# A change to a kernel

A Trainium2 kernel in Tile for eight cores. Each change is traced through the code before it is run; then its result is given, and at the end why.

## The inputs

From the reference program:

~~~python
D_MODEL = 1024
BATCH = 1
SEQ = 2048
DEPTH = 1
EXPAND = 2
D_INNER = EXPAND * D_MODEL
D_SB = D_INNER // 2
D_SSD = D_INNER - D_SB
SB_HEAD_DIM = 64
SB_HEADS = D_SB // SB_HEAD_DIM
SB_BLOCK = 128
SSD_HEAD_DIM = 64
SSD_HEADS = D_SSD // SSD_HEAD_DIM
SSD_GROUPS = 2
SSD_STATE = 128
SSD_CHUNK = 128
CONV_W = 4
CONV_DIM = D_SSD + 2 * SSD_GROUPS * SSD_STATE
D_IN_PROJ = 4 * D_SB + D_SSD + CONV_DIM + SSD_HEADS
EPS = 1e-6
kernel_name = "hymba_stickbreaking_ssd_layer"
_drawn_inputs = setup_float32
def setup_float32(seed: int = 0) -> dict:
    key = jax.random.key(0)
    ks = jax.random.split(key, 14)
    f32 = jnp.float32
    x = jax.random.normal(ks[0], (BATCH, SEQ, D_MODEL), f32)
    norm_w = 1.0 + 0.02 * jax.random.normal(ks[1], (DEPTH, D_MODEL), f32)
    w_in = jax.random.normal(ks[2], (DEPTH, D_MODEL, D_IN_PROJ), f32) * D_MODEL ** -0.5
    q_norm_w = 1.0 + 0.02 * jax.random.normal(ks[3], (DEPTH, SB_HEAD_DIM), f32)
    k_norm_w = 1.0 + 0.02 * jax.random.normal(ks[4], (DEPTH, SB_HEAD_DIM), f32)
    conv_w = jax.random.normal(ks[5], (DEPTH, CONV_W, CONV_DIM), f32) * CONV_W ** -0.5
    conv_b = 0.01 * jax.random.normal(ks[6], (DEPTH, CONV_DIM), f32)
    u = jax.random.uniform(ks[7], (DEPTH, SSD_HEADS), f32)
    dt0 = jnp.exp(u * (math.log(0.1) - math.log(0.001)) + math.log(0.001))
    dt_bias = dt0 + jnp.log(-jnp.expm1(-dt0))
    A_log = jnp.log(jax.random.uniform(ks[8], (DEPTH, SSD_HEADS), f32, minval=1.0, maxval=16.0))
    D_skip = 1.0 + 0.02 * jax.random.normal(ks[9], (DEPTH, SSD_HEADS), f32)
    sb_norm_w = 1.0 + 0.02 * jax.random.normal(ks[10], (DEPTH, D_SB), f32)
    ssd_norm_w = 1.0 + 0.02 * jax.random.normal(ks[11], (DEPTH, D_SSD), f32)
    w_out = jax.random.normal(ks[12], (DEPTH, D_INNER, D_MODEL), f32) * D_INNER ** -0.5
    return {"x": x, "norm_w": norm_w, "w_in": w_in, "q_norm_w": q_norm_w,
            "k_norm_w": k_norm_w, "conv_w": conv_w, "conv_b": conv_b,
            "dt_bias": dt_bias, "A_log": A_log, "D_skip": D_skip,
            "sb_norm_w": sb_norm_w, "ssd_norm_w": ssd_norm_w, "w_out": w_out}
def setup_float32(seed=0):
    import zlib
    import numpy as np
    out = dict(_drawn_inputs(seed))
    spreads = {}
    factors = {'q_norm_w': 8.0,
     'k_norm_w': 8.0,
     'conv_b': 7.279,
     'D_skip': 7.032,
     'sb_norm_w': 5.843,
     'ssd_norm_w': 5.686}
    for name, (base, spread) in spreads.items():
        noise = np.random.default_rng([zlib.crc32(name.encode()), seed]).standard_normal(out[name].shape)
        drawn = base * np.exp(spread * noise) if base else spread * noise
        out[name] = __import__('jax').numpy.asarray(drawn.astype(out[name].dtype))
    for name, factor in factors.items():
        out[name] = (out[name] * factor).astype(out[name].dtype)
    return out
def setup_inputs():
    return {k: jnp.asarray(v).astype(jnp.bfloat16) for k, v in setup_float32(0).items()}
~~~

## The kernel

This version passes the check below. Parts that the changes do not touch are left out, as marked.

~~~python
from concourse import bass, mybir
F32 = mybir.dt.float32
BF = mybir.dt.bfloat16
AF = mybir.ActivationFunctionType
ALU = mybir.AluOpType
AX = mybir.AxisListType
EPS = 1e-6
NEG = -29952.0
def input_shard_spec():
    return {}
def hi16(ap):
    names = " ".join("abcd"[i] for i in range(len(ap.shape) - 2))
    v = ap.bitcast(BF)
    return v.rearrange(f"p {names} (f two) -> p {names} f two", two=2)[..., 1]
def kernel(tc, ins, outs):
# ... lines 16 to 18 left out
    groups = [list(range(8))]
# ... lines 20 to 22 left out
    def after(inst, prev):
        tc.add_manual_dep(inst.ins, prev.ins.name, NoSync, reason="engine order")
    from itertools import cycle
    stream = cycle(range(4))
    from contextlib import ExitStack
    es = ExitStack()
    with es, nc.allow_non_contiguous_dma(reason="small parameter loads"):
        cst = es.enter_context(tc.tile_pool(name="cst", bufs=1))
        per = es.enter_context(tc.tile_pool(name="per", bufs=1))
        ps = es.enter_context(tc.tile_pool(name="ps", bufs=1, space=PS))
# ... lines 33 to 39 stand in the diff
        xo = st[:, 0]
        nc.sync.dma_start(out=xo[:, 0, :], in_=x[0, bass.ds(pid * 128, 128), :])
        nc.scalar.dma_start(out=xo[:, 1, :], in_=x[0, bass.ds(pid_act * 128 + 1024, 128), :])
        ident = cst.tile([128, 128], BF, name="ident")
        nc.gpsimd.memset(ident[:], 0.0)
        nc.gpsimd.affine_select(out=ident[:], in_=ident[:], compare_op=ALU.not_equal, fill=1.0, base=0, pattern=[[-1, 128]], channel_multiplier=1)
        mhalf = cst.tile([128, 8], F32, name="mhalf")
# ... lines 47 to 49 left out
        W1 = per.tile([128, 8, 386], BF, name="W1", tag="W1", bufs=1)
        W2 = per.tile([128, 8, 256], BF, name="W2", tag="W2", bufs=1)
        W3 = per.tile([128, 8, 192], BF, name="W3", tag="W3", bufs=1)
        grp4 = pid // 4 * 4
        def wload(dst, off):
            n = dst.shape[2]
# ... lines 56 to 61 left out
        for i, nm in enumerate(("dt_bias", "A_log", "D_skip")):
            nc.sync.dma_start(out=hp[:, i, :], in_=ins[nm][0:1, bass.ds(pid * 2, 2)].to_broadcast([128, 2]))
# ... lines 64 to 68 left out
        def rsq(dst, src, scale, n):
            a = nc.gpsimd.tensor_scalar(out=dst, in0=src, scalar1=scale, scalar2=EPS, op0=ALU.mult, op1=ALU.add)
            return a, nc.gpsimd.tensor_tensor(out=dst, in0=dst, in1=mhalf[:, 0:n], op=ALU.pow)
        def late_loads(behind):
            ld = []
            ld.append(wload(W3[:, :, 0:128], pid * 128 + 5120))
            ld.append(wload(W3[:, :, 128:160], pid * 32 + 6144))
            ld.append(wload(W3[:, :, 160:192], pid * 32 + 6400))
            for i, rows, off in ((0, slice(0, 128), pid * 128), (1, slice(0, 32), pid * 32 + 1024), (1, slice(32, 64), pid * 32 + 1280)):
# ... lines 78 to 86 left out
        hT = [per.tile([128, 8, 8, 128], BF, name=f"hT{p}", tag="big", bufs=2) for p in range(2)]
        hown = [st[:, 1, p, :].rearrange("p (k t) -> p k t", k=8) for p in range(2)]
        for p in range(2):
# ... lines 90 to 103 left out
            with tc.collective(replica_groups=groups, stream=next(stream), shared_outs=[hT[p][:]], sems=1) as cc:
                (rs,) = cc.sems
                inc = cc.remote_dma_broadcast_einops(hT[p][:].rearrange("p r k t -> p r (k t)"), st[:, 1, p, :], remote_sem=rs, repeat="R p f -> S p R f")
# ... lines 107 to 110 left out
        ones = cst.tile([128, 128], BF, name="ones")
# ... lines 112 to 115 left out
        after(nc.gpsimd.affine_select(out=ntri[:], in_=nones[:], compare_op=ALU.is_gt, fill=0.0, base=0, pattern=[[-1, 128]], channel_multiplier=1), pw)
# ... lines 117 to 119 left out
        after(nc.gpsimd.affine_select(out=sbmask[:], in_=zero[:], compare_op=ALU.is_gt, fill=NEG, base=0, pattern=[[1, 128]], channel_multiplier=-1), pw)
        sdmask = cst.tile([128, 128], BF, name="sdmask")
        after(nc.gpsimd.affine_select(out=sdmask[:], in_=zero[:], compare_op=ALU.is_ge, fill=NEG, base=0, pattern=[[1, 128]], channel_multiplier=-1), pw)
# ... lines 123 to 125 left out
        after(nc.gpsimd.affine_select(out=triuf[:], in_=onesf[:], compare_op=ALU.is_ge, fill=0.0, base=0, pattern=[[1, 128]], channel_multiplier=-1), pw)
# ... lines 127 to 136 left out
        def proj_qkv(T):
            acc = mmt("pqkv")
# ... lines 139 to 141 left out
            raw, sq = rs_[:, 0], rs_[:, 1]
# ... lines 143 to 145 left out
            nc.vector.tensor_tensor(out=dtr[:, T, :], in0=acc[:, 384:386], in1=hp[:, 0, :], op=ALU.add)
            nc.scalar.activation(sq.rearrange("p a b -> p (a b)"), rf, AF.Square)
            ss = cst.tile([128, 4], F32, name="ssq", tag="ssq", bufs=4)
            red = nc.vector.tensor_reduce(ss[:], sq, axis=AX.X, op=ALU.add)
            rq = cst.tile([128, 4], F32, name="rq", tag="rq", bufs=4)
            rsq(rq[:], ss[:], 1.0 / 64, 4)
            def scaled(nxt=None):
                qn = spp.tile([128, 4, 64], BF, name="qn", tag="qn", bufs=4)
                i = nc.vector.tensor_tensor(out=qn[:], in0=raw, in1=rq[:].unsqueeze(2).to_broadcast([128, 4, 64]), op=ALU.mult)
# ... lines 155 to 158 left out
        def turn_qk(T, qn):
            tq = mmt("tq", BF, tag="tp", bufs=1)
# ... lines 161 to 163 left out
            sl = slice(T * 128, T * 128 + 128)
            for h in range(2):
                hs = slice(64 * h, 64 * h + 64)
                nc.vector.tensor_scalar(out=qz[h][hs, sl], in0=tq[hs, 0:128], scalar1=wqk[hs, :], scalar2=None, op0=ALU.mult)
            nc.scalar.copy(kT[:, sl], tq[:, 128:256])
        xbc_t = per.tile([128, 3, 2048], BF, name="xbc", tag="xbc", bufs=1)
# ... lines 170 to 173 left out
        def late_constants(behind):
            after(nc.vector.tensor_copy(onwf[:], onw[:]), behind)
            for i, n in enumerate(NCH):
                after(nc.vector.tensor_copy(cwf[0:n, i, :], cw[0:n, i, :]), behind)
                dgs[i] = spp.tile([128, 4, 128], BF, name="dg", tag="dg", bufs=2)
                for t in range(4):
                    nc.vector.tensor_scalar(out=dgs[i][0:n, t, 0:n], in0=ident[0:n, 0:n], scalar1=cwf[0:n, i, t:t + 1], scalar2=None, op0=ALU.mult)
        U = {}
        NCH = (128, 64)
        conv_out = [xbc[0], None]
        def proj_xbc(i, q4):
            n = NCH[i]
            if q4 == 0:
                if i == 1:
                    bc = per.tile([128, 2048], BF, name="bc", tag="e3", bufs=1)
                    conv_out[1] = bc[0:64, :]
            acc = mmt("pc")
            for k in range(8):
                nc.tensor.matmul(acc[0:n, :], lhsT=W3[:, k, i * 128:i * 128 + n], rhs=hT[q4 // 2][:, 4 * (q4 % 2):4 * (q4 % 2) + 4, k, :], start=(k == 0), stop=(k == 7))
            u = spp.tile([128, 516], BF, name="U", tag="U", bufs=3)
            if q4 == 0:
                nc.vector.memset(u[0:n, 0:3], 0.0)
            else:
                nc.vector.tensor_copy(u[0:n, 0:3], U[i, q4 - 1][0:n, 512:515])
            (nc.scalar.copy if i else nc.vector.tensor_copy)(u[0:n, 3:515], acc[0:n, :])
            U[i, q4] = u
        def conv(i, q4):
            n = NCH[i]
            cv = mmt("cv")
            for t in range(4):
                nc.tensor.matmul(cv[0:n, :], lhsT=dgs[i][0:n, t, 0:n], rhs=U[i, q4][0:n, t:t + 512], start=(t == 0), stop=(t == 3))
            co = conv_out[i][:, 512 * q4:512 * q4 + 512]
            if i:
                nc.scalar.activation(co, cv[0:n, :], AF.Identity, bias=cwf[0:n, i, 4:5])
            else:
                nc.vector.tensor_scalar(out=co, in0=cv[0:n, :], scalar1=cwf[0:n, i, 4:5], scalar2=None, op0=ALU.add)
            if (i, q4) == (1, 3):
                share_bc()
        bcd = nc.dram_tensor("bc_all", [512, 2048], BF)
        def share_bc():
            with tc.collective(replica_groups=groups, stream=next(stream), shared_outs=[bcd[:, :]], sems=1) as cc:
                (rs,) = cc.sems
                inc = cc.remote_dma_broadcast_einops(bcd[:, :], conv_out[1], remote_sem=rs, repeat="R p f -> S (R p) f")
# ... lines 217 to 219 left out
                for r in range(4):
                    nc.sync.dma_start(out=xbc[1 + k][32 * r:32 * r + 32, :], in_=bv[bass.ds(grp4 + r, 1), k, :, :].rearrange("o p f -> (o p) f"))
        zh = per.tile([128, 16, 256], BF, name="zh", tag="st", bufs=1)
        def proj_z(T):
            acc = mmt("pz")
            for k in range(8):
                nc.tensor.matmul(acc[:, 0:256], lhsT=h_tile(T, k), rhs=W2[:, k, :], start=(k == 0), stop=(k == 7))
            (nc.scalar.copy if T >= 10 else nc.vector.tensor_copy)(zh[:, T, :], acc[:, 0:256])
        Et = {}
        def alloc_e(Q):
            if Q == 3:
                e3 = per.tile([128, 6, 2048], BF, name="e3", tag="e3", bufs=1)
            for J in range(Q + 1):
                for h in range(2):
                    if J == Q:
                        Et[Q, J, h] = per.tile([128, 1280], BF, name=f"E{Q}{J}{h}", tag="Ed", bufs=4)[:]
                    elif Q == 3:
                        Et[Q, J, h] = e3[:, 2 * J + h, :]
                    else:
                        Et[Q, J, h] = per.tile([128, 2048], BF, name=f"E{Q}{J}{h}", tag="Eo", bufs=4)[:]
        DOFF = [0, 512, 896, 1152]
        def evw(Q, J, h, b):
            if J == Q:
                return Et[Q, J, h][:, DOFF[b]:DOFF[b] + 512 - 128 * b], 128 * b
            return Et[Q, J, h][:, 512 * b:512 * b + 512], 0
        G = {}
        Yd = {}
        class Step:
            def __init__(self, u, Q, j1, h):
                self.u, self.Q, self.j1, self.h = u, Q, j1, h
                self.diag = j1 >= 4 * Q
                self.offs = [max(0, 128 * (j - 4 * Q)) for j in (j1, j1 - 1)]
            def first(self):
                S = spp.tile([128, 1024], F32, name="S", tag="S", bufs=4)
                self.z, self.S = [], []
                at = 0
                Q, h = self.Q, self.h
                for a in range(2):
# ... lines 258 to 261 left out
                    if self.diag:
                        nc.tensor.matmul(z[:, 0:128], lhsT=ident[:], rhs=sbmask[:], start=False, stop=True, skip_group_check=True)
                    nc.scalar.activation(S[:, at:at + n], z[:, 0:n], AF.Softplus)
                    self.z.append(z)
                    self.S.append(S[:, at:at + n])
                    at += n
                self.out = None
                self.Y = [None, self.S[0]]
                if self.diag:
                    last = self.j1 % 4 == 1
                    if last:
                        self.Y[0] = Yd[Q, h]
                        self.Y[1] = self.grow(Yd[Q, h], self.S[0])
# ... lines 275 to 283 stand in the diff
                nc.gpsimd.tensor_copy(Y2[:, 0:128], S[:, 0:128])
                nc.gpsimd.tensor_tensor(out=Y2[:, 128:n], in0=Y, in1=S[:, 128:n], op=ALU.add)
                return Y2[:, 0:n]
            def second(self):
                for a in range(2):
                    z, S, Y = self.z[a], self.S[a], self.Y[a]
                    n = S.shape[1]
                    nc.tensor.matmul(z[:, 0:n], lhsT=ntri[:], rhs=hi16(S), start=False, stop=True, skip_group_check=True)
                    if Y is not None:
                        nc.tensor.matmul(z[:, n - Y.shape[1]:n], lhsT=nones[:], rhs=hi16(Y), start=False, stop=True, skip_group_check=True)
                    j = self.j1 - a
                    nc.vector.tensor_tensor(out=evw(self.Q, j // 4, self.h, j % 4)[0], in0=z[:, 0:n], in1=S, op=ALU.subtract)
# ... lines 296 to 303 stand in the diff
            else:
                nc.vector.tensor_tensor(out=G[Q][:, J - 1, :], in0=cs[:, 0:8], in1=G[Q][:, J, :], op=ALU.add)
        def gates(Q):
            z4 = zh[:, 4 * Q:4 * Q + 4, :]
            nc.scalar.activation(z4, z4, AF.Silu)
        def silu_xbc(i, hf):
# ... lines 310 to 316 stand in the diff
            with tc.collective(replica_groups=groups, stream=next(stream), shared_outs=[dst], sems=1) as cc:
                (rs,) = cc.sems
                inc = cc.remote_dma_broadcast_einops(dst, gsend[:], remote_sem=rs, rearrange="R p S f -> S p R f")
                cc.wait_inc(rs, inc, acquire=[dst])
        def send4(i, g, Q):
            tp = mmt("tg", BF, tag="tp", bufs=1)
            for a in range(4):
                nc.tensor.transpose(tp[:, a * 128:(a + 1) * 128], g[:, a, :], ident[:])
            gsend = lat.tile([128, 8, 64], BF, name="gs", tag="gs", bufs=2)
            nc.vector.tensor_copy(gsend[:].rearrange("p a b -> p (a b)"), tp[:, 0:512])
            exchange(i, Q, gsend)
        oacc, Gq = {}, {}
        def exp_g(Q):
            if Q > 0:
                Gq[Q] = cst.tile([128, 6, 2, 4], F32, name=f"G{Q}")
                nc.scalar.activation(Gq[Q][:, 0:2 * Q].rearrange("p a b c -> p (a b c)"), G[Q][:, 0:2 * Q, :].rearrange("p a b -> p (a b)"), AF.Exp, scale=-1.0)
        def exp_e(Q, J, h):
            E = Et[Q, J, h]
            nc.scalar.activation(E, E, AF.Exp)
        def pv(Q, J, half):
            o = mmt("o")
            ov = o[:].rearrange("p (i h d) -> p i h d", i=4, h=2)
            for i in range(4):
                for h in range(2):
                    bs = [b for b in half if J < Q or b <= i]
                    for n, b in enumerate(bs):
                        e, off = evw(Q, J, h, b)
                        nc.tensor.matmul(ov[:, i, h, :], lhsT=e[:, i * 128 - off:i * 128 - off + 128], rhs=v[:, 4 * J + b, 64 * h:64 * h + 64],
                                         start=(n == 0), stop=(n == len(bs) - 1))
            if J == Q:
                oacc[Q] = lat.tile([128, 4, 2, 64], F32, name="oacc", tag="oacc", bufs=2)
                nc.vector.tensor_copy(oacc[Q][:], ov)
            else:
                acc = oacc[Q]
# ... lines 351 to 357 stand in the diff
                for half in ((2, 3), (0, 1)):
                    r.append((0.6, lambda J=J, half=half: pv(Q, J, half)))
            return r
        def attn_end(Q):
            g = lat.tile([128, 4, 128], BF, name="gsb", tag="gb", bufs=1)
            nc.vector.tensor_tensor(out=g[:], in0=oacc[Q][:].rearrange("p i h d -> p i (h d)"), in1=zh[:, 4 * Q:4 * Q + 4, 0:128], op=ALU.mult)
            return lambda: send4(0, g, Q)
        dts = per.tile([128, 32], F32, name="dts")
        ab = cst.tile([128, 2], F32, name="ab")
        dtb = dts[:].rearrange("p (a b) -> p a b", b=2)
        dA = lat.tile([128, 16, 2], F32, name="dA")
        dAh = lat.tile([128, 32], BF, name="dAh")
        dAl = lat.tile([128, 32], BF, name="dAl")
        acs = lat.tile([128, 32], F32, name="acs")
        ea = lat.tile([128, 16, 2], F32, name="ea")
        de = lat.tile([128, 16, 2], F32, name="de")
        dec = lat.tile([128, 16, 2], F32, name="dec")
        diagD = cst.tile([128, 128], BF, name="diagD")
        state = lat.tile([128, 128], F32, name="state")
        fl = lambda t: t[:].rearrange("p a b -> p (a b)")
        nab = cst.tile([128, 2], F32, name="nab")
        def ssd_da():
            nc.vector.tensor_tensor(out=dA[:], in0=dtb, in1=nab[:].unsqueeze(1).to_broadcast([128, 16, 2]), op=ALU.mult)
            nc.vector.tensor_copy(dAh[:], fl(dA))
            nc.vector.tensor_tensor(out=dAl[:], in0=fl(dA), in1=dAh[:], op=ALU.subtract)
        def ssd_setup():
            a1 = mmt("a1", tag="cs", bufs=1)
            nc.tensor.matmul(a1[:, 0:32], lhsT=triuf[:], rhs=fl(dA), start=True, stop=True)
            a2 = mmt("a2")
            nc.tensor.matmul(a2[:, 0:32], lhsT=onesf[:], rhs=fl(dA), start=True, stop=True)
            nc.vector.tensor_copy(acs[:], a1[:, 0:32])
            dd = lat.tile([128, 32], F32, name="dd")
            nc.vector.tensor_tensor(out=dd[:], in0=a2[:, 0:32], in1=acs[:], op=ALU.subtract)
            nc.scalar.activation(fl(de), dd[:], AF.Exp)
            nc.scalar.activation(fl(ea), acs[:], AF.Exp)
            nc.scalar.activation(fl(dec), a2[:, 0:32], AF.Exp)
# ... lines 394 to 400 stand in the diff
            c2 = 2 * p2
            if p2 % 4 == 0:
                La.append(per.tile([128, 4, 2, 2, 128], BF, name=f"L{p2 // 4}", tag=("W1", "L1")[p2 // 4], bufs=1))
            ar = mmt("ar")
            for a in range(4):
                ch = c2 * 2 + a
                sl = ar[:, a * 128:(a + 1) * 128]
                nc.tensor.matmul(sl, lhsT=dAh[:, ch:ch + 1].to_broadcast([128, 128]), rhs=triu[:], start=True, stop=False)
                nc.tensor.matmul(sl, lhsT=dAl[:, ch:ch + 1].to_broadcast([128, 128]), rhs=triu[:], start=False, stop=False)
                nc.tensor.matmul(sl, lhsT=ident[:], rhs=sdmask[:], start=False, stop=True)
            seg = k2("seg", [128, 4, 128])
            nc.vector.tensor_tensor(out=seg[:], in0=ar[:].rearrange("p (a t) -> p a t", a=4), in1=acs[:, c2 * 2:c2 * 2 + 4].unsqueeze(2).to_broadcast([128, 4, 128]), op=ALU.subtract)
            Lt[p2] = La[p2 // 4][:, p2 % 4], seg
        def ssd_exp(p2):
            L, seg = Lt[p2]
            nc.scalar.activation(L.rearrange("p c h t -> p (c h t)"), seg[:].rearrange("p a t -> p (a t)"), AF.Exp)
        def ssd_a(p2):
            cb = mmt("cb")
            for a in range(2):
                cs = slice((2 * p2 + a) * 128, (2 * p2 + a) * 128 + 128)
                nc.tensor.matmul(cb[:, a * 128:a * 128 + 128], lhsT=xbc[1][:, cs], rhs=xbc[2][:, cs], start=True, stop=True)
            wt = lat.tile([128, 2, 2, 128], BF, name="wt", tag="wt", bufs=3)
            cbs = lat.tile([128, 2, 128], BF, name="cbs", tag="cbs", bufs=1)
            nc.scalar.copy(cbs[:].rearrange("p c t -> p (c t)"), cb[:, 0:256])
            nc.vector.tensor_tensor(out=wt[:], in0=cbs[:].unsqueeze(2).to_broadcast([128, 2, 2, 128]), in1=Lt[p2][0], op=ALU.mult)
            tp = mmt("tx", BF, tag="tp", bufs=1)
            for a in range(2):
                cs = slice((2 * p2 + a) * 128, (2 * p2 + a) * 128 + 128)
                nc.tensor.transpose(tp[:, a * 128:a * 128 + 128], xbc[0][:, cs], ident[:])
                nc.tensor.transpose(tp[:, 256 + a * 128:384 + a * 128], xbc[1][:, cs], ident[:])
            dt2 = dtb[:, 2 * p2:2 * p2 + 2, :].rearrange("p a b -> p (a b)").unsqueeze(2).to_broadcast([128, 4, 64])
            de2 = de[:, 2 * p2:2 * p2 + 2, :].rearrange("p a b -> p (a b)").unsqueeze(2).to_broadcast([128, 4, 64])
            xdt = lat.tile([128, 4, 64], BF, name="xdt", tag="xdt", bufs=3)
            nc.vector.tensor_tensor(out=xdt[:], in0=tp[:, 0:256].rearrange("p (h d) -> p h d", d=64), in1=dt2, op=ALU.mult)
            bt = lat.tile([128, 256], BF, name="bt", tag="bt", bufs=2)
            nc.scalar.copy(bt[:], tp[:, 256:512])
            xde = lat.tile([128, 4, 64], BF, name="xde", tag="xde", bufs=2)
            nc.gpsimd.tensor_tensor(out=xde[:], in0=xdt[:], in1=de2, op=ALU.mult)
            wts[p2] = wt, xdt, bt, xde
        gss = {}
        stbs = {}
        def ssd_s(p2):
            wt, xdt, bt, xde = wts[p2]
            st = mmt("st", tag="cs", bufs=1)
# ... lines 445 to 459 stand in the diff
            yd, yo = yy[:, 0:256], yy[:, 256:512]
            for a in range(2):
                c = 2 * p2 + a
                cs = slice(c * 128, c * 128 + 128)
                y = yd[:, a * 128:a * 128 + 128]
                nc.tensor.matmul(y, lhsT=xbc[0][:, cs], rhs=diagD[:], start=True, stop=True)
                for h in range(2):
                    nc.tensor.matmul(y[:, 64 * h:64 * h + 64], lhsT=wt[:, a, h, :], rhs=xdt[:, 2 * a + h, :], start=False, stop=True, skip_group_check=True)
                nc.tensor.matmul(yo[:, a * 128:a * 128 + 128], lhsT=xbc[2][:, cs], rhs=stbs[c][:], start=True, stop=True)
            c2 = 2 * p2
            y1 = k2("y1", [128, 4, 64])
            y1f = y1[:].rearrange("p a d -> p (a d)")
            nc.vector.tensor_tensor(out=y1[:], in0=yo.rearrange("p (a d) -> p a d", d=64), in1=ea[:, c2:c2 + 2, :].rearrange("p a b -> p (a b)").unsqueeze(2).to_broadcast([128, 4, 64]), op=ALU.mult)
            nc.vector.tensor_tensor(out=y1f, in0=yd, in1=y1f, op=ALU.add)
            Q, half = divmod(p2, 2)
            if half == 0:
                gss[Q] = lat.tile([128, 4, 128], BF, name="gssd", tag="g", bufs=2)
            g = gss[Q][:, 2 * half:2 * half + 2, :]
            nc.gpsimd.tensor_tensor(out=g, in0=y1f.rearrange("p (a b) -> p a b", a=2), in1=zh[:, c2:c2 + 2, 128:256], op=ALU.mult)
        wo = [None, None]
        xrs = [None]
        def load_wo():
            xr = per.tile([128, 2, 1024], BF, name="xr", tag="W2", bufs=1)
            xrs[0] = xr
            for Q, (p, q) in PAIR.items():
                nc.sync.dma_start(out=xr[64 * q:64 * q + 64, p, :], in_=x[0, bass.ds(pid * 64 + Q * 512, 64), :])
            for i in range(2):
                wo[i] = per.tile([128, 8, 1024], BF, name=f"wo{i}", tag="big", bufs=2)
# ... lines 488 to 490 left out
        def scale_wo(m):
            w = wo[m // 8][:, m % 8, :]
            if m >= 8:
                nc.scalar.activation(w, w, AF.Copy, scale=onwf[:, m:m + 1])
            else:
                nc.vector.tensor_scalar(out=w, in0=w, scalar1=onwf[:, m:m + 1], scalar2=None, op0=ALU.mult)
        def squares(src):
            sq = k2("sqg", [128, src.shape[1], src.shape[2] * (src.shape[3] if len(src.shape) > 3 else 1)], BF)
            dst = sq[:] if len(src.shape) == 3 else sq[:].rearrange("p s (q t) -> p s q t", q=2)
            nc.vector.tensor_tensor(out=dst, in0=src, in1=src, op=ALU.mult)
            return sq
        def rnorm(sq, hs, name):
            sp = mmt("ssg", tag="cs", bufs=1)
            for s in range(8):
                nc.tensor.matmul(sp[hs, 0:1], lhsT=sq[:, s, :], rhs=ones[:, 0:1], start=(s == 0), stop=(s == 7))
            r = cst.tile([128, 1], F32, name=name)
            nc.vector.tensor_copy(r[hs, :], sp[hs, 0:1])
# ... lines 508 to 514 stand in the diff
                ns = NS[n]
# ... lines 516 to 526 stand in the diff
            if not shared:
                e3 = per.tile([128, 12, 1024], BF, name="ofull", tag="e3", bufs=1)
                shared[1] = e3[:, 0:8, :]
                shared[0, 0] = e3[:, 8:12, :].rearrange("p a (b f) -> p (a b) f", b=2)
                shared[0, 512] = per.tile([128, 8, 512], BF, name="ofull2", tag="xbc", bufs=1)[:]
            p, q0 = PAIR[Qs[0]]
            ofull = shared[1][:, :, ns] if p else shared[0, ns.start]
            P = slice(64 * q0, 64 * q0 + 64 * len(Qs))
            dst = ofull[P]
            with tc.collective(replica_groups=groups, stream=next(stream), shared_outs=[dst], sems=1) as cc:
                (rs,) = cc.sems
                inc = cc.remote_dma_broadcast_einops(dst, ob[P, ns], remote_sem=rs, repeat="R p f -> S p R f")
                cc.wait_inc(rs, inc, acquire=[dst])
            for Q in Qs:
                hs = slice(64 * PAIR[Q][1], 64 * PAIR[Q][1] + 64)
                nc.sync.dma_start(out=out[0, Q * 512:Q * 512 + 512, ns].rearrange("(s t) d -> t s d", t=64), in_=ofull[hs])
        shared = {}
        NS = [slice(0, 512), slice(512, 1024)]
        ALL = slice(0, 128)
        def half_ssd(p):
            t = per.tile([128, 1024], F32, name=f"ot{p}", tag=("W3", "L1")[p], bufs=1)
# ... lines 548 to 557 stand in the diff
        def pull(budget):
            credit[0] += budget
            while fill and credit[0] > 0:
                c, f = fill.pop(0)
                f()
                credit[0] -= c
            credit[0] = min(credit[0], 0.0)
        def drain():
            while fill:
                fill.pop(0)[1]()
            credit[0] = 0.0
        sc_wait = []
        def scale_next(red=None):
            if sc_wait:
                T, f = sc_wait.pop(0)
                tq_wait.append((T, f(red)))
        def qkv_piece(T):
            f, red = proj_qkv(T)
            scale_next(red)
            if T == 6:
                late_constants(red)
            sc_wait.append((T, f))
            if len(tq_wait) > 2:
                turn_qk(*tq_wait.pop(0))
        def turn_next():
            if not tq_wait:
                scale_next()
            if tq_wait:
                turn_qk(*tq_wait.pop(0))
        def xbc_piece(i, q4):
            proj_xbc(i, q4)
            if cv_wait:
# ... lines 590 to 597 stand in the diff
                for h in range(2):
                    steps.append(Step(u0[0], Q, j1, h))
                    u0[0] += 1
# ... lines 601 to 607 stand in the diff
                if pend:
                    carry(*pend)
                    pend = None
# ... lines 611 to 618 stand in the diff
                pull(1.15 if J == Q else 1.8)
        with tc.manual_schedule(engines={mybir.EngineType.PE, mybir.EngineType.Activation}):
            def turns(T1):
                while tq_wait and tq_wait[0][0] <= T1:
                    turn_next()
            def do(c, f):
# ... lines 625 to 665 stand in the diff
                    ssd_seg(p2)
                for p2 in range(2 - 2 * J, 4 - 2 * J):
                    ssd_exp(p2)
                    pull(0.5)
            for p2 in range(6, 8):
                ssd_seg(p2)
# ... lines 672 to 715 stand in the diff
            def hd(p):
                ts[p], later_[1, p] = half_ssd(p)
            def alloc_ob():
                ob_[0] = per.tile([128, 2, 1024], BF, name="obs", tag="W1", bufs=1)
            def hq(Q):
                later_[0, Q] = half_sb_q(Q, ts[1], ob_[0][:, 1, :])
            def hb():
                later_[0, 4] = half_sb(0, ts[0])
            gates(2)
            gates(3)
            exp_g(3)
            nxt = lambda l, k: [l.pop(0) for _ in range(min(k, len(l)))]
# ... lines 728 to 734 stand in the diff
            do(0.3, lambda: ends[2]())
            for m in range(8):
                scale_wo(m)
            for J in (2, 1, 0):
# ... lines 739 to 745 stand in the diff
                    do(0.0, alloc_ob)
                    do(2.2, hb)
                    do(2.1, lambda: later_[0, 4]())
            do(0.0, lambda: ends.update({3: attn_end(3)}))
            do(2.2, lambda: hd(1))
            do(2.1, lambda: later_[1, 1]())
            do(0.3, lambda: ends[3]())
# ... lines 753 to 766 stand in the diff
~~~

## The check

Each version is built for the chip and then run in the instruction-level simulator with its race detector on. The run must end, and the outputs must be finite and agree with the reference within bounds. A version can fail by a data race, a semaphore race, a deadlock, NaN or inf, wrong values, a read of memory that it has not written, or a refusal by the build. The simulator fills memory that was never written with NaN and refuses most reads of bytes that still belong to an earlier tile. Tile gives a tile its slot at its first write; tiles of one tag take their slots in the order in which the code first writes them, while other ready work may be reordered; a deadlock over slots is found when the kernel is built.

## Change 1, to the kernel above

~~~diff
--- before.py
+++ after.py
@@ -33,7 +33,7 @@
         spp = es.enter_context(tc.tile_pool(name="spp", bufs=1))
         lat = spp
         def k2(name, shape, dt=F32):
-            return spp.tile(shape, dt, name=name, tag="k2", bufs=7)
+            return spp.tile(shape, dt, name=name, tag="k2", bufs=6)
         def mmt(name, dt=F32, tag="mm", bufs=2):
             return ps.tile([128, 512 if dt == F32 else 1024], dt, name=name, tag=tag, bufs=bufs)
         st = per.tile([128, 2, 2, 1024], BF, name="st", tag="st", bufs=1)
@@ -275,9 +275,7 @@
                     if not last or Q > 0:
                         self.out = Yd[Q, h] = self.grow(self.Y[1], self.S[1])
                 elif self.j1 > 1:
-                    Y = k2("Y", [128, 512])
-                    nc.gpsimd.tensor_tensor(out=Y[:], in0=self.S[0], in1=self.S[1], op=ALU.add)
-                    self.out = Y[:]
+                    self.out = self.S
             def grow(self, Y, S):
                 n = S.shape[1]
                 Y2 = k2("Y", [128, 512])
@@ -296,8 +294,10 @@
         def carry(Q, J, Ys):
             cs = mmt("cs", tag="cs", bufs=1)
             for h in range(2):
+                src = Ys[h] if isinstance(Ys[h], list) else [Ys[h]]
                 for i in range(4):
-                    nc.tensor.matmul(cs[:, h * 4 + i:h * 4 + i + 1], lhsT=hi16(Ys[h][:, i * 128:(i + 1) * 128]), rhs=ones[:, 0:1], start=True, stop=True)
+                    for n, y in enumerate(src):
+                        nc.tensor.matmul(cs[:, h * 4 + i:h * 4 + i + 1], lhsT=hi16(y[:, i * 128:(i + 1) * 128]), rhs=ones[:, 0:1], start=(n == 0), stop=(n == len(src) - 1))
             if J == 2 * Q:
                 G[Q] = cst.tile([128, 6, 8], F32, name=f"R{Q}")
                 nc.vector.tensor_copy(G[Q][:, J - 1, :], cs[:, 0:8])
@@ -310,7 +310,7 @@
             xb = xbc[i][:, 1024 * hf:1024 * hf + 1024]
             nc.scalar.activation(xb, xb, AF.Silu)
         grecv = [[lat.tile([128, 8, 2, 64], BF, name=f"gr{i}{p}") for p in range(2)] for i in range(2)]
-        PAIR = {0: (0, 0), 2: (0, 1), 3: (1, 0), 1: (1, 1)}
+        PAIR = {1: (0, 0), 2: (0, 1), 3: (1, 0), 0: (1, 1)}
         def exchange(i, Q, gsend):
             p, q = PAIR[Q]
             dst = grecv[i][p][:, :, q, :]
@@ -351,7 +351,7 @@
                 tmp = k2("otmp", [128, 4, 2, 64])
                 gb = Gq[Q][:, 2 * J + half[0] // 2, :, :].rearrange("p h i -> p i h").unsqueeze(3).to_broadcast([128, 4, 2, 64])
                 nc.vector.tensor_tensor(out=tmp[:], in0=ov, in1=gb, op=ALU.mult)
-                (nc.vector if Q == 1 else nc.gpsimd).tensor_tensor(out=acc[:], in0=acc[:], in1=tmp[:], op=ALU.add)
+                nc.gpsimd.tensor_tensor(out=acc[:], in0=acc[:], in1=tmp[:], op=ALU.add)
         def pv_list(Q):
             r = [(0.9, lambda: pv(Q, Q, (0, 1, 2, 3)))]
             for J in range(Q - 1, -1, -1):
@@ -394,7 +394,7 @@
             for h in range(2):
                 hsl = slice(64 * h, 64 * h + 64)
                 nc.vector.tensor_scalar(out=diagD[:, hsl], in0=ident[:, hsl], scalar1=hp[:, 2, h:h + 1], scalar2=None, op0=ALU.mult)
-            nc.vector.memset(state[:], 0.0)
+            nc.gpsimd.memset(state[:], 0.0)
         Lt, wts, xds = {}, {}, {}
         La = [per.tile([128, 4, 2, 2, 128], BF, name=f"L{i}", tag=f"W{1 + 2 * i}", bufs=1) for i in range(0)]
         def ssd_seg(p2):
@@ -445,15 +445,20 @@
             for a in range(2):
                 if 2 * p2 + a < 15:
                     nc.tensor.matmul(st[:, a * 128:a * 128 + 128], lhsT=bt[:, a * 128:a * 128 + 128], rhs=xde[:, 2 * a:2 * a + 2, :].rearrange("p h d -> p (h d)"), start=True, stop=True)
+            sts = lat.tile([128, 2, 128], F32, name="sts", tag="sts", bufs=1)
+            if p2 < 7:
+                nc.scalar.copy(sts[:].rearrange("p a b -> p (a b)"), st[:, 0:256])
+            else:
+                nc.scalar.copy(sts[:, 0, :], st[:, 0:128])
             for a in range(2):
                 c = 2 * p2 + a
                 stb = lat.tile([128, 128], BF, name="stb", tag="stb", bufs=6)
-                nc.vector.tensor_copy(stb[:], state[:])
+                nc.gpsimd.tensor_copy(stb[:], state[:])
                 stbs[c] = stb
                 if c < 15:
-                    for h in range(2):
-                        hsl = slice(64 * h, 64 * h + 64)
-                        nc.vector.scalar_tensor_tensor(out=state[:, hsl], in0=state[:, hsl], scalar=dec[:, c, h:h + 1], in1=st[:, a * 128 + 64 * h:a * 128 + 64 * h + 64], op0=ALU.mult, op1=ALU.add)
+                    s2 = state[:].rearrange("p (h d) -> p h d", h=2)
+                    nc.gpsimd.tensor_tensor(out=s2, in0=s2, in1=dec[:, c, :].unsqueeze(2).to_broadcast([128, 2, 64]), op=ALU.mult)
+                    nc.gpsimd.tensor_tensor(out=state[:], in0=state[:], in1=sts[:, a, :], op=ALU.add)
         def ssd_b(p2):
             wt, xdt, bt, xde = wts[p2]
             yy = mmt("yy")
@@ -508,7 +513,7 @@
             nc.gpsimd.tensor_scalar(out=r[hs, :], in0=r[hs, :], scalar1=1.0 / 1024, scalar2=EPS, op0=ALU.mult, op1=ALU.add)
             nc.gpsimd.tensor_tensor(out=r[hs, :], in0=r[hs, :], in1=mhalf[hs, 0:1], op=ALU.pow)
             return r
-        def half(i, g, hs, base, out, name, done=None):
+        def half(i, g, hs, base, out, name, done=None, hurry=False):
             sq = squares(g)
             rr = []
             def piece(n):
@@ -516,11 +521,13 @@
                 op = mmt("op", tag="mm", bufs=2)
                 for s in range(8):
                     nc.tensor.matmul(op[hs, :], lhsT=g[:, s], rhs=wo[i][:, s, ns], start=(s == 0), stop=(s == 7))
-                if n == 0:
+                if n == 0 and not rr:
                     rr.append(rnorm(sq, hs, name))
                 nc.vector.scalar_tensor_tensor(out=out[hs, ns], in0=op[hs, :], scalar=rr[0][hs, :], in1=base[hs, ns], op0=ALU.mult, op1=ALU.add)
                 if done:
                     done(ns)
+            if hurry:
+                rr.append(rnorm(sq, hs, name))
             piece(0)
             return lambda: piece(1)
         def share(ob, Qs, ns):
@@ -548,10 +555,10 @@
             return t, half(1, grecv[1][p][:], ALL, xrs[0][:, p, :], t, f"rd{p}")
         def half_sb(p, t):
             ob = ob_[0][:, p, :]
-            return half(0, grecv[0][p][:], ALL, t, ob, f"rb{p}", lambda ns: share(ob, (0, 2), ns))
+            return half(0, grecv[0][p][:], ALL, t, ob, f"rb{p}", lambda ns: share(ob, (1, 2), ns))
         def half_sb_q(Q, t, ob):
             p, q = PAIR[Q]
-            return half(0, grecv[0][p][:, :, q, :], slice(64 * q, 64 * q + 64), t, ob, f"rq{Q}", lambda ns: share(ob, (Q,), ns))
+            return half(0, grecv[0][p][:, :, q, :], slice(64 * q, 64 * q + 64), t, ob, f"rq{Q}", lambda ns: share(ob, (Q,), ns), Q == 0)
         fill = []
         credit = [0.0]
         tq_wait, cv_wait = [], []
@@ -590,8 +597,7 @@
                 fill.insert(0, (1.05, lambda c=cv_wait.pop(0): conv(*c)))
             cv_wait.append((i, q4))
         u0 = [0]
-        STEP = 1.9
-        def attend(Q):
+        def attend(Q, step):
             alloc_e(Q)
             steps = []
             for j1 in range(4 * Q + 3, 0, -2):
@@ -601,7 +607,7 @@
             steps[0].first()
             pend = None
             for u, sp in enumerate(steps):
-                pull(STEP)
+                pull(step)
                 if u + 1 < len(steps):
                     steps[u + 1].first()
                 sp.second()
@@ -611,8 +617,9 @@
                 J = sp.j1 // 2
                 if sp.h == 1 and 0 < J <= 2 * Q:
                     pend = (Q, J, [steps[u - 1].out, sp.out])
-            if pend:
-                carry(*pend)
+                    if not sp.diag:
+                        carry(*pend)
+                        pend = None
         def exps(Q, J):
             for h in range(2):
                 exp_e(Q, J, h)
@@ -625,41 +632,40 @@
                 fill.append((c, f))
             nc.scalar.activation(ab[:], hp[:, 1, :], AF.Exp)
             nc.vector.tensor_scalar(out=nab[:], in0=ab[:], scalar1=-1.0, scalar2=None, op0=ALU.mult)
-            for T in range(7):
+            for T in range(11):
                 qkv_piece(T)
-            for T in range(7, 11):
+            xb = [(2.1, lambda c=(i, q4): xbc_piece(*c)) for i in (1, 0) for q4 in range(4)]
+            for T in range(11, 16):
                 do(1.7, lambda T=T: qkv_piece(T))
-            attend(0)
-            drain()
-            xb = [(2.1, lambda c=(i, q4): xbc_piece(*c)) for i in (1, 0) for q4 in range(4)]
-            for T in range(11, 15):
-                qkv_piece(T)
-            fill += xb[0:2]
-            drain()
+            fill += xb[0:3]
+            attend(1, 1.9)
             turns(11)
-            do(1.7, lambda: qkv_piece(15))
-            fill += xb[2:5]
+            fill += xb[3:5]
             for T in range(8):
                 do(1.06, lambda T=T: proj_z(T))
                 if T < 4:
                     do(0.15, turn_next)
-            attend(2)
+            attend(2, 1.9)
             while tq_wait or sc_wait:
                 fill.pop(0)[1]()
             nc.scalar.activation(dts[:], dtr[:].rearrange("p a b -> p (a b)"), AF.Softplus)
             ssd_da()
             fill += xb[5:]
             do(1.05, lambda: conv(*cv_wait.pop(0)))
-            exps(0, 0)
-            exps(2, 2)
-            ssd_setup()
+            exp_g(1)
             exp_g(2)
             ends = {}
-            pvs = [(0.9, lambda: pv(0, 0, (0, 1, 2, 3)))] + pv_list(2)
+            p1, p2_ = pv_list(1), pv_list(2)
+            exps(1, 1)
+            exps(1, 0)
+            ssd_setup()
+            fill[0:0] = p1[:1]
+            fill[2:2] = p1[1:2]
+            fill[4:4] = p1[2:3]
+            do(0.0, lambda: ends.update({1: attn_end(1)}))
             for p2 in range(2):
                 ssd_seg(p2)
-            fill[0:0] = [pvs.pop(0)]
-            fill.insert(2, pvs.pop(0))
+            exps(2, 2)
             for J in (1, 0):
                 exps(2, J)
                 for p2 in range(4 - 2 * J, 6 - 2 * J):
@@ -672,44 +678,45 @@
             for p2 in range(4, 8):
                 ssd_exp(p2)
                 pull(0.5)
-            drain()
             zs = [(1.06, lambda T=T: proj_z(T)) for T in range(8, 16)]
-            fill += [pvs.pop(0), pvs.pop(0), zs.pop(0), pvs.pop(0), zs.pop(0), pvs.pop(0), zs.pop(0)]
+            for a in range(5):
+                fill += [p2_[a], zs.pop(0)] if a < 3 else [p2_[a]]
             for Q in range(2):
                 gates(Q)
                 pull(0.9)
             for hf in range(2):
                 for i in (1, 2, 0):
+                    if i == 0 and cv_wait:
+                        while cv_wait:
+                            fill.pop(0)[1]()
                     silu_xbc(i, hf)
                     pull(0.9)
+            drain()
             order = []
             for p2 in range(9):
                 if p2 < 8:
                     order.append((0.55, lambda p2=p2: ssd_a(p2)))
                 if p2 > 0:
-                    order.append((0.15, lambda p2=p2: ssd_s(p2 - 1)))
+                    order.append((0.25, lambda p2=p2: ssd_s(p2 - 1)))
                 if p2 > 1:
                     order.append((0.6, lambda p2=p2: ssd_b(p2 - 2)))
             order.append((0.6, lambda: ssd_b(7)))
-            sends = [(0.3, lambda Q=Q: send4(1, gss[Q], Q)) for Q in range(4)]
-            do(0.0, lambda: ends.update({0: attn_end(0)}))
-            fill += zs[:3]
-            zs = zs[3:]
-            do(0.3, lambda: ends[0]())
+            sends = {Q: (0.3, lambda Q=Q: send4(1, gss[Q], Q)) for Q in range(4)}
+            fill += zs[:2]
+            do(0.3, lambda: ends[1]())
+            zs = zs[2:]
             for a in range(17):
                 fill.append(order.pop(0))
                 if zs and a % 2 == 0:
                     fill.append(zs.pop(0))
                     if not zs:
                         do(0.0, load_wo)
-                if a == 9:
-                    fill.append(sends.pop(0))
-            do(0.5, lambda: scale_wo(8))
-            do(0.5, lambda: scale_wo(9))
-            fill.append(sends.pop(0))
-            for m in range(10, 16):
-                do(0.5, lambda m=m: scale_wo(m))
-            attend(3)
+                if a == 10:
+                    fill.append(sends[0])
+                if a > 8:
+                    do(0.1, lambda m=a - 1: scale_wo(m))
+            fill.append(sends[1])
+            attend(3, 0.95)
             drain()
             pvs = pv_list(3)
             ts, ob_, later_ = {}, {}, {}
@@ -728,7 +735,7 @@
             fill += nxt(order, 4)
             do(0.0, lambda: ends.update({2: attn_end(2)}))
             fill += nxt(order, 2)
-            fill.append(sends.pop(0))
+            fill.append(sends[2])
             fill += nxt(order, 1)
             exps(3, 3)
             do(*pvs.pop(0))
@@ -739,7 +746,7 @@
                 exps(3, J)
                 fill += nxt(pvs, 2)
                 if J == 2:
-                    fill.append(sends.pop(0))
+                    fill.append(sends[3])
                     do(2.2, lambda: hd(0))
                     do(2.1, lambda: later_[1, 0]())
                 elif J == 1:
@@ -753,14 +760,10 @@
             do(4.0, lambda: 0)
             do(2.2, lambda: hq(3))
             do(2.1, lambda: later_[0, 3]())
-            attend(1)
-            exp_g(1)
-            pvs = pv_list(1)
-            exps(1, 1)
-            fill.insert(0, pvs.pop(0))
-            exps(1, 0)
-            fill[0:0] = pvs
+            attend(0, 1.9)
+            exps(0, 0)
             drain()
-            attn_end(1)()
-            hq(1)
-            later_[0, 1]()
+            pv(0, 0, (0, 1, 2, 3))
+            attn_end(0)()
+            hq(0)
+            later_[0, 0]()
~~~

### Trace

1. The hunks in diff order.
   - `k2` goes from 7 to 6 slots of 2 KB.
   - Off-diagonal `Step.out` becomes the list `self.S` in place of a summed `Y`.
   - `carry` accumulates over that list into `cs`.
   - `PAIR` swaps blocks 0 and 1.
   - The `oacc` add always runs on GpSimd, and so does the `state` memset.
   - `ssd_s` copies PSUM `st` to a new SBUF tile `sts` and updates `state` on GpSimd.
   - `half` gains `hurry`, and `share` takes `(1, 2)`.
   - `attend` takes `step`, and off-diagonal carries run at once.
   - The attention order goes from 0, 2, 3, 1 to 1, 2, 3, 0. The fill lists, the `pv` calls, the sends and `scale_wo` move with it. Tags touched by the new order include `Ed`, `Eo`, `e3`, `W1`, `W2`, `big`, `k2`.

2. `k2` with 6 slots. For Q > 0 the diagonal steps make a (first step), b (second), c and d (third), e and f (fourth).
   - `steps[3].first()` runs before `steps[2].second()`, so a to f are live together: exactly 6. The old off-diagonal `Y` is gone.
   - In the exp stage, `seg` 0 to 3 are four live tiles plus a passing `otmp`, which also fits.
   - Does `proj_qkv` hold a `k2` tile across a pull? The line that makes `rs_` is left out, so this stays undecided and carries no weight.

3. Is the list in `out` safe against the 4 `S` slots? At the immediate carry after step u, the live `S` tiles are those of u-1, u and u+1 (whose `first()` has run). That is 3 of 4. Each slice `y[:, i*128:(i+1)*128]` lies inside a 512-wide S, because `offs` is 0 off the diagonal.

4. `carry` accumulation. Column h*4+i gets `start=(n == 0)` and then one accumulating matmul before the next column starts. The Trainium skill's PSUM page says a start clears the bits of the whole bank but not the data. A finished column is therefore kept, and the second matmul of a column finds its own bit set. `stop` falls on n = 1 for lists and n = 0 for single tiles.

5. Does dropping `if pend: carry(*pend)` after the loop lose one? The only deferred case is the diagonal J = 2Q with Q > 0, and at least two off-diagonal steps follow it, so the loop's own `if pend` takes it. Q = 0 has no J > 0. Row order in `G` stays descending.

6. `PAIR` and `share`. `PAIR[1]` = (0,0) and `PAIR[2]` = (0,1), so `share(ob, (1, 2), ns)` covers partitions 0 to 127. `hq(0)` uses partitions 64 to 127 of p = 1. `xr` rows follow `PAIR.items()`. The indices agree.

7. `ssd_s` operands. `sts` is written by ScalarE from PSUM. GpSimd then touches only `state`, `dec`, `sts` and `stb`, all in SBUF, so the ban on GpSimd in PSUM is kept. At p2 = 7, c = 14 reads `sts[:, 0]`, which is written, and c = 15 skips the update.

8. Are queries and keys ready for `attend(1, 1.9)`? After `qkv_piece(10)`, blocks 0 to 9 are scaled and `tq_wait` keeps the last two (8, 9), so 0 to 7 are turned: exactly what Q = 1 needs. During its 8 steps, credit 15.2 covers 5×1.7 + 3×2.1 = 14.8. Piece 15 therefore runs and 0 to 12 are turned before `attend(2)`, which needs 0 to 11.

9. Score tiles under the new order. `alloc_e` is unchanged.
   - Diagonal tiles use `tag="Ed", bufs=4`. Q = 1 takes 2 and Q = 2 takes 2, so they fit.
   - Off-diagonal tiles with Q < 3 use `tag="Eo", bufs=4`. Q = 1 has J = 0 for two heads: `E100` and `E101`. Q = 2 has J = 1 and J = 0: `E210`, `E211`, `E200`, `E201`. The total is 6 tiles over 4 slots.
   - In the old order, `attend(0)` took no `Eo` and `attend(2)` took 4. `attend(1)` came last, long after the Q = 2 `pv` calls.

10. Are `E100` and `E101` released before Q = 2 needs their slots? Their last readers are the matmuls of `pv(1, 0, half)`, preceded by `exps(1, 0)`. Both are issued after `attend(2, 1.9)` returns: `p1, p2_ = pv_list(1), pv_list(2)`, `exps(1, 1)`, `exps(1, 0)`, and then `fill[0:0] = p1[:1]`. The fill list during `attend(2)` holds only `xbc`, `conv`, `proj_z` and turn pieces. No reader of `E100` is in it.

11. First writes in `attend(2)`, in step order from `second()`:
    - j1 = 11 and 9 write `Ed`.
    - j1 = 7 (h = 0, 1) first writes `E210` and `E211`, filling `Eo` slots 3 and 4.
    - j1 = 5 writes the same tiles again.
    - j1 = 3, h = 0 first writes `E200`. No slot is free, so the VectorE subtract `out=evw(...)` must wait for `E100` to be released.

12. Can the engines get past that wait to `pv(1, 0)`? PE and Activation are under `tc.manual_schedule`, so they keep program order.
    - The stuck subtract reads `z`, so the step's two `z` tiles stay held. j1 = 3, h = 1 holds two more behind `E201`.
    - PSUM has 8 banks. `mm` takes 2, `tp` 1 and `cs` 1, leaving at most 4 for `z`. The line that makes `z` is left out, but no more than 4 can exist outside those tags.
    - j1 = 1, h = 0 then needs two more `z` tiles in `first()`. PE stops there, and ACT stops at that step's Softplus.
    - `exps(1, 0)` stands behind that Softplus and `pv(1, 0)` behind those matmuls. `E100` is never freed.

    The cycle is: `E200` write → `E100` release → `pv(1, 0)` → `z` of j1 = 1 → subtract of j1 = 3 → `E200` write. Reordering on VectorE or GpSimd cannot break it, since the blocked links are in-order PE work and slots.

13. Remaining places, briefly.
    - `load_wo` follows `proj_z(15)` in the FIFO fill, so `W2` and `big` are free by then.
    - `scale_wo(8..15)` follows `load_wo`.
    - `hurry` runs `rnorm` before `piece(0)`, and `not rr` prevents a second one.
    - SBUF shrinks by 2 KB for `k2` and grows by 1 KB for `sts`, so space is no new risk.

14. Weighing. The carry, `PAIR` and GpSimd changes hold on the printed lines. The `Eo` demand of 6 against 4 slots, with the releasing reads issued after `attend(2)`, closes a cycle on every schedule. A deadlock over slots is found at build time, before any value is computed. The forecast is a deadlock.

Verdict before the run: it deadlocks (chance of passing: 4 in 100).

### Result

The version deadlocked.

~~~text
concourse.bass_interp.DeadlockException: Deadlock detected!
Tile wo1_2033 (needed by I-2034, InstDMACopy from kernel.py::495) is waiting for a slot of tag 'big' of pool 'per' (bufs=2); all of that tag's slots are held by hT0_140, hT1_141.
Tile E200_879 (needed by I-1226, InstTensorTensor from kernel.py::293) is waiting for a slot of tag 'Eo' of pool 'per' (bufs=4); all of that tag's slots are held by E100_544, E101_545, E210_881, E211_882.
Tile z_1231 (needed by I-1232, InstMatmult from kernel.py::261) is waiting for a slot of tag 'z0' of pool 'ps' (bufs=2); all of that tag's slots are held by z_1179, z_1182.
Tile xr_2027 (needed by I-2028, InstDMACopy from kernel.py::490) is waiting for a slot of tag 'W2' of pool 'per' (bufs=1); all of that tag's slots are held by W2_123.
If the tiles on a line above must be live at the same time, raise bufs= for their tag or give some of them another tag.
Core 0, ins I-1233, InstActivation from kernel.py::264 deadlocked waiting for instruction I-1232, InstMatmult from kernel.py::261 to complete in instruction I-1233
Core 0, ins I-1235, InstMatmult from kernel.py::261 deadlocked waiting for instruction I-1232, InstMatmult from kernel.py::261 to start in instruction I-1235
Core 0, ins I-1236, InstActivation from kernel.py::264 deadlocked waiting for instruction I-1235, InstMatmult from kernel.py::261 to complete in instruction I-1236
Core 0, ins I-1236, InstActivation from kernel.py::264 deadlocked waiting for instruction I-1233, InstActivation from kernel.py::264 to start in instruction I-1236
Core 0, ins I-1237, InstMatmult from kernel.py::289 deadlocked waiting for instruction I-1235, InstMatmult from kernel.py::261 to start in instruction I-1237
Core 0, ins I-1238, InstTensorTensor from kernel.py::293 deadlocked waiting for instruction I-1237, InstMatmult from kernel.py::289 to complete in instruction I-1238
[cut]
~~~

## Trying a fix

Steps 9 to 12 found this fault. The message's `E200_879` line names it: four `Eo` slots held by `E100_544`, `E101_545`, `E210_881` and `E211_882`, with `z_1231` short of a `z0` bank. The `wo1` and `xr` lines are work queued behind it. The `e3` slot holds six such rows and only `bc` then, so `E100` and `E101` can live there. A second slip: `attn_end(1)` is traced before `gates(1)`.

~~~diff
--- before.py
+++ after.py
@@ -186,6 +186,5 @@
             if q4 == 0:
                 if i == 1:
-                    bc = per.tile([128, 2048], BF, name="bc", tag="e3", bufs=1)
-                    conv_out[1] = bc[0:64, :]
+                    conv_out[1] = Et["bc"][0:64, :]
             acc = mmt("pc")
             for k in range(8):
@@ -228,11 +227,13 @@
         Et = {}
         def alloc_e(Q):
-            if Q == 3:
-                e3 = per.tile([128, 6, 2048], BF, name="e3", tag="e3", bufs=1)
+            if Q in (1, 3):
+                e3 = per.tile([128, 6, 2048], BF, name=f"e3{Q}", tag="e3", bufs=1)
+                if Q == 1:
+                    Et["bc"] = e3[:, 2, :]
             for J in range(Q + 1):
                 for h in range(2):
                     if J == Q:
                         Et[Q, J, h] = per.tile([128, 1280], BF, name=f"E{Q}{J}{h}", tag="Ed", bufs=4)[:]
-                    elif Q == 3:
+                    elif Q in (1, 3):
                         Et[Q, J, h] = e3[:, 2 * J + h, :]
                     else:
@@ -663,5 +664,4 @@
             fill[2:2] = p1[1:2]
             fill[4:4] = p1[2:3]
-            do(0.0, lambda: ends.update({1: attn_end(1)}))
             for p2 in range(2):
                 ssd_seg(p2)
@@ -703,4 +703,5 @@
             order.append((0.6, lambda: ssd_b(7)))
             sends = {Q: (0.3, lambda Q=Q: send4(1, gss[Q], Q)) for Q in range(4)}
+            do(0.0, lambda: ends.update({1: attn_end(1)}))
             fill += zs[:2]
             do(0.3, lambda: ends[1]())
~~~

`Eo` now serves only the four tiles of Q = 2. The shared tile needs no space beyond the 24 KB slot, and `pv(1, 0)` and the `bc` broadcast are issued before `attend(3)` takes it. With `attn_end(1)` after the gates, `oacc` holds blocks 1 and 2, which its two slots allow. The risk is a later slot or value fault in the unreached second half, or an earlier `e3` user in a left-out line. A pass is likelier than not. Chance of passing: 77 in 100.

The patched version passed the check.

The run confirms that the slot cycle is gone and that the check finds no other fault; the patched version was not run on a chip. The patch cures the fault and keeps the new block order. `bc` and the Q = 1 scores now hold the `e3` slot together, and `attn_end(1)` is issued later than the change had it. No run tested that move alone, so its need rests on the count of pulls.

## Why change 1 failed

Tile frees a slot only after every accessor of the tile in it, and PE and Activation keep the written order under `manual_schedule`. When the read that releases a tile cannot run until later tiles of the tag are written, the tag must hold all of them that are live together. Before the change `attend(0)` took no `Eo` tile, and `attend(1)` came after the `pv` calls of Q = 2, so four slots were enough. After it, the four `Eo` tiles of Q = 2 came on top of `E100` and `E101`, whose last readers stood on PE behind score matmuls that needed the banks of the blocked subtract.

On a chip. The build stops while the instructions are being ordered, so no program exists and nothing reaches a chip.

The trace in hindsight. The forecast was right. Steps 9 to 12 decided it, and step 11 named the very tile that the message reports. Step 12 is false where it says j1 = 3, h = 1 "holds two more behind `E201`": its `second()` is issued after the `first()` of j1 = 1, h = 0, and the message has I-1237 waiting for I-1235, not for a slot. Step 5's "Q = 0 has no J > 0" is false, since j1 = 3 gives J = 1; no carry is lost, because the test is `0 < J <= 2 * Q`. Step 8's "14.8" omits two `conv` inserts of 1.05 from `xbc_piece`; the sum is 16.9, and the five `qkv_piece` entries still run first. The trace did not ask whether `attn_end(1)` reads `zh` before `gates(1)` has been applied. On the printed lines it does: the pulls reach it before the loop over `gates(Q)`. The deadlock came before any value could show this. Step 2's `rs_` doubt rested on a left-out line and stays open; the patched version passed with six `k2` slots.

To carry over. When a change reorders phases that share a pool tag, add up the tiles that are first written before the earlier phase's last reader is issued and are not yet released, and compare with `bufs`. If they exceed it, follow the in-order engines and the other slots to see whether that reader must wait for the blocked write. Then check that each moved reader still follows the in-place writes it relies on.
